# A change to a kernel

A Trainium2 kernel in raw Bass. Each change is traced through the code before it is run; then its result is given, and at the end why.

## The inputs

From the reference program:

~~~python
D_MODEL = 2048
BATCH = 1
SEQ = 256
DEPTH = 1
D_CONV = D_MODEL // 2
CONV_WIDTH = 3
N_HEADS = 16
N_KV_HEADS = 4
HEAD_DIM = 64
D_ATTN = N_HEADS * HEAD_DIM
D_KV = N_KV_HEADS * HEAD_DIM
WINDOW = 128
BLOCK = 128
ROPE_THETA = 10000.0
N_BRANCH = 2
D_FF = 5632
EPS = 1e-6
SPLIT_SIZES = (D_CONV, D_CONV, D_CONV, D_ATTN, D_KV, D_KV, D_MODEL, D_MODEL)
SPLIT_POINTS = tuple(int(p) for p in np.cumsum(SPLIT_SIZES)[:-1])
D_IN_PROJ = int(sum(SPLIT_SIZES))
D_MIX = D_MODEL
CONV_CH = D_MIX // 2
N_Q_HEADS = (D_MIX - CONV_CH) // HEAD_DIM
N_KV_HEADS_2 = 2
GQA_GROUP = N_Q_HEADS // N_KV_HEADS_2
ATTN_CH = N_Q_HEADS * HEAD_DIM
KV_CH = N_KV_HEADS_2 * HEAD_DIM
IN_COLS = 2 * CONV_CH + ATTN_CH + 2 * KV_CH
CONV_K = 31
ROT_DIM = HEAD_DIM // 4
ROPE_THETA_2 = 500000.0
N_KEYS = 128
N_EXPERTS = N_KEYS * N_KEYS
PEER_HEADS = 8
PEER_KEY_DIM = 256
PEER_HALF = PEER_KEY_DIM // 2
PEER_TOPK = 16
PEER_CHUNK = 128
_drawn_inputs = setup_inputs
def setup_inputs(seed=0):
    out = dict(first_inputs(seed))
    for name, value in second_inputs(seed + 1).items():
        if name != "x":
            out[name + "_2"] = value
    return out
def setup_inputs(seed=0):
    import zlib
    import numpy as np
    out = dict(_drawn_inputs(seed))
    spreads = {}
    factors = {'b_gate': 4.656,
     'sink_logits': 8.0,
     'norm1_g_2': 2.89,
     'conv_ln_g_2': 13.504,
     'conv_ln_b_2': 13.058,
     'q_norm_g_2': 7.602,
     'k_norm_g_2': 8.0,
     'attn_sinks_2': 164.902,
     'conv_dw_b_2': 6.001,
     'norm2_g_2': 5.788}
    for name, (base, spread) in spreads.items():
        noise = np.random.default_rng([zlib.crc32(name.encode()), seed]).standard_normal(out[name].shape)
        drawn = base * np.exp(spread * noise) if base else spread * noise
        out[name] = __import__('jax').numpy.asarray(drawn.astype(out[name].dtype))
    for name, factor in factors.items():
        out[name] = (out[name] * factor).astype(out[name].dtype)
    return out
~~~

## The kernel

This version passes the check below. Parts that the changes do not touch are left out, as marked.

~~~python
from contextlib import ExitStack
import numpy as np
import concourse.bass as bass
from concourse import mybir
F32 = mybir.dt.float32
F32R = mybir.dt.float32r
I32 = mybir.dt.int32
U32 = mybir.dt.uint32
ALU = mybir.AluOpType
ACT = mybir.ActivationFunctionType
AX = mybir.AxisListType
D = 2048
S = 256
EPS = 1e-6
NRAW = 5
NHI = 4
LOOK = 3
CONSTS = {}
PARAMS = {}
def _columns(table, sizes):
    at = 0
# ... lines 22 to 29 left out
def constants():
    c = np.zeros((128, N_CONST), np.float32)
    def put(name, a):
        at, n = CONSTS[name]
# ... lines 34 to 46 left out
    put("iota", np.tile(np.arange(16), (128, 1)))
    return c
class Engine:
    def __init__(self, sem):
        self.sem, self.n, self.queue, self.passed = sem, 0, [], {}
    def wait(self, *marks):
        for m in marks:
# ... lines 54 to 59 left out
            if self.passed.get(id(sem), 0) < value:
                self.passed[id(sem)] = value
                self.queue.append(lambda e, sem=sem, value=value: e.wait_ge(sem, value))
    def do(self, fn, *marks):
        self.wait(*marks)
        self.n += 1
        self.queue.append(lambda e: fn(e).then_inc(self.sem, 1))
        return (self.sem, self.n)
    def dma(self, fn, landing, *marks):
        self.wait(*marks)
        landing[1] += 16
        self.queue.append(lambda e: fn(e).then_inc(landing[0], 16))
        return (landing[0], landing[1])
    def run(self, e):
        for step in self.queue:
# ... lines 75 to 79 left out
def _program(nc, a, out, ctx):
    def sem(name):
        return ctx.enter_context(nc.semaphore(name))
    PE, DV, AC, PO, SP = [Engine(sem("s_" + n)) for n in ("pe", "dve", "act", "pool", "sp")]
    base = [16640]
    def at(name, shape, dt=F32, offset=None):
        size = 4 * int(np.prod(shape[1:]))
        if offset is None:
            offset = base[0]
            base[0] += (size + 31) // 32 * 32
            assert base[0] <= 229344, (name, base[0])
        return nc.alloc_sbuf_tensor_at(name, shape, dt, offset=offset)
# ... lines 92 to 95 left out
    SM = at("SM", [128, 256])
    ROT = at("ROT", [128, 12, 16])
    POSI = at("POSI", [128, 2], I32)
    RES = at("RES", [128, 2, D])
    UN = at("UN", [128, 2, D])
    GB = at("GB", [128, D])
# ... lines 102 to 107 left out
    FH = at("FH", [128, 16, S], F32R)
    FL = at("FL", [128, 16, S], F32R)
    arena = base[0]
    def over(name, shape, where, dt=F32):
        return at(name, shape, dt, offset=arena + where)
    K = 1024
# ... lines 114 to 117 left out
    GT = over("GT", [128, 4, S], 30 * K)
    AV = [over(f"AV{i}", [128, 4, S], 4 * K * i) for i in range(2)]
    GV = [over(f"GV{i}", [128, 4, S], 8 * K + 4 * K * i) for i in range(2)]
    GB1 = over("GB1", [128, D], 16 * K)
    QT2 = QT
    KT2 = over("KT2", [128, 2, S], 8 * K)
    V2 = over("V2", [128, 2, 128], 10 * K)
    PT2 = over("PT2", [128, 2, 16, 128], 11 * K)
    Z2 = over("Z2", [128, 2, 1280], 11 * K)
    KD2 = over("KD2", [128, 2, 2, 128], 21 * K)
    HP = over("HP", [128, 8, 286], 27 * K)
    SG = over("SG", [128, 4, S], 36 * K)
    SUB = over("SUB", [128, 2, 16, 128], 0)
# ... lines 131 to 141 stand in the diff
    def const(name):
        o, n = CONSTS[name]
        return CONST[:, o:o + n]
    def par(name, i, n=1):
        o, _ = PARAMS[name]
        return PAR[:, o + i:o + i + n]
    ident = const("ident")
# ... lines 149 to 154 stand in the diff
    l_g = [landing(f"l_g{i}") for i in range(NG)]
# ... lines 156 to 162 stand in the diff
    for dst, src in ((SINK[:, 0, :], rows(a["sinks"][0])), (SINK[:, 1, :], rows(a["sinks"][1])),
                     (QKG[:, 0, :], rows(a["qkg"][0])), (QKG[:, 1, :], rows(a["qkg"][1])),
                     (POSI[:], a["pos"])):
        m_small = PO.dma(lambda e, dst=dst, src=src: e.dma_start(dst, src), l_small)
    units = []
    def add_units(name, groups, width=512):
        w = a[name]
        for g in groups:
            for u in range(w.shape[1]):
                units.append((w[g, u], 2 * width))
    add_units("w_in", [6, 7, 8, 2, 4, 0, 3, 5, 1, 9, 10, 11, 12])
    add_units("w_out_a", range(4))
    for g in range(4):
        add_units("w_in", [13 + g])
        add_units("w_o_attn", [g])
    add_units("w_mix_out", range(4))
    thirds = [range(0, 4), range(4, 8), range(8, 11)]
    for th in thirds:
        for q in th:
            add_units("ffn_w_up", [q, 11 + q])
        for g in range(4):
            for u in range(2 * th[0], 2 * th[-1] + 2):
                units.append((a["ffn_w_down"][g, u], 1024))
# ... lines 186 to 192 stand in the diff
        while len(hi_done) <= min(n, len(units) - 1):
            i = len(hi_done)
            while len(landed) <= min(i + NRAW - 1, len(units) - 1):
                j = len(landed)
                free = [hi_done[j - NRAW], lo_done[j - NRAW]] if j >= NRAW else None
                src, w = units[j]
                landed.append(SP.dma(lambda e, j=j, src=src, w=w: e.dma_start(RAW[:, j % NRAW, 0:w], src),
                                     l_raw[j % NRAW], free))
            w = units[i][1]
            raw, hi, lo = RAW[:, i % NRAW, 0:w], HI[:, i % NHI, 0:w], LO[:, i % NHI, 0:w]
            used = mm_done[i - NHI] if i >= NHI else None
            hi_done.append(AC.do(lambda e, raw=raw, hi=hi: e.activation(hi, raw, ACT.Copy), landed[i], used))
# ... lines 205 to 220 stand in the diff
        pair = groups[0] % 2
# ... lines 222 to 227 stand in the diff
            lo = LO[:, i % NHI, 0:2 * width].rearrange("p (k n) -> p k n", k=2)
            first, last = u == 0, u == nk // 2 - 1
            def fn(e, u=u, hi=hi, lo=lo, first=first, last=last):
                if by_token:
                    for t in range(2):
                        o = banks[t][:, 0:width]
                        for k in range(2):
                            x, y = (z[:, k0 + 2 * u + k, 128 * t:128 * t + 128] for z in (xh, xl))
                            f, l = first and k == 0, last and k == 1
                            e.matmul(o, x, hi[:, k, :], start=f, stop=False, skip_group_check=True)
                            e.matmul(o, x, lo[:, k, :], start=False, stop=False, skip_group_check=True)
                            m = e.matmul(o, y, hi[:, k, :], start=False, stop=l, skip_group_check=True)
                    return m
                for c in range(width // 128):
                    o = banks[c // 2][:, 256 * (c % 2):256 * (c % 2) + 256]
                    for k in range(2):
                        x, y = (z[:, k0 + 2 * u + k, :] for z in (xh, xl))
                        h, w = (z[:, k, 128 * c:128 * c + 128] for z in (hi, lo))
                        f, l = first and k == 0 and c % 2 == 0, last and k == 1 and c % 2 == 1
                        e.matmul(o, h, x, start=f, stop=False, skip_group_check=True)
                        e.matmul(o, h, y, start=False, stop=False, skip_group_check=True)
                        m = e.matmul(o, w, x, start=False, stop=l, skip_group_check=True)
                return m
            mm_done.append(PE.do(fn, hi_done[i], lo_done[i], acc_free[pair] if first else None,
                                 ready(k0 + 2 * u + 1)))
            step()
        return pair, banks, mm_done[-1]
# ... lines 255 to 260 left out
    def rstd(ss, inv_n, v, y, m):
        m1 = DV.do(lambda e: e.tensor_scalar(v, ss, inv_n, EPS, ALU.mult, ALU.add), m)
        m2 = DV.do(lambda e: e.reciprocal(y, v), m1)
        m3 = AC.do(lambda e: e.activation(y, y, ACT.Sqrt), m2)
        m4 = DV.do(lambda e: e.tensor_tensor(ss, y, y, ALU.mult), m3)
        m5 = DV.do(lambda e: e.tensor_tensor(ss, ss, v, ALU.mult), m4)
        m6 = DV.do(lambda e: e.tensor_scalar(ss, ss, -0.5, 1.5, ALU.mult, ALU.add), m5)
        return DV.do(lambda e: e.tensor_tensor(y, y, ss, ALU.mult), m6)
    SSQ = SM[:, 0:8].rearrange("p (t g) -> p t g", t=2)
    m_ssq = [None]
# ... lines 271 to 289 stand in the diff
                def fn(e, q=q, t=t, b=b):
                    for j in range(4):
# ... lines 292 to 298 stand in the diff
                ml = DV.do(lambda e, h=h, l=l, src=src: e.tensor_tensor(l, src, h.bitcast(F32), ALU.subtract), mh)
                t_free[i] = [mh, ml]
# ... lines 301 to 307 stand in the diff
        return [mh, ml]
    def two(b):
        return b.rearrange("p (c s) -> p c s", c=2)
    def attention(nkv, q_tok, k_tok, v_tok, qt_, kt_, sc, pt, mask, sink, at0, m_in, res_box):
        per = 8 // nkv
        m_q, m_k = [], []
        for t in range(2):
            for g in range(2):
                i, b, fr = spare()
                def fn(e, t=t, g=g, b=b):
# ... lines 318 to 323 left out
                t_free[i] = AC.do(lambda e, b=b, d=d: e.activation(
                    d, b.rearrange("p (k s) -> p k s", k=4), ACT.Copy, scale=0.125), m)
                m_q.append(t_free[i])
                yield
            i, b, fr = spare()
            def fn(e, t=t, b=b):
                for j in range(nkv):
                    m = e.transpose(b[:, 128 * j:128 * j + 128], k_tok[:, t, j, :], ident)
                return m
            m_turn = PE.do(fn, fr, m_in)
            d = kt_[:, 0:nkv, 128 * t:128 * t + 128]
            t_free[i] = DV.do(lambda e, b=b, d=d: e.tensor_copy(
                d, b[:, 0:128 * nkv].rearrange("p (k s) -> p k s", k=nkv)), m_turn)
            m_k.append(t_free[i])
            yield
        s4 = sc.rearrange("p (h r) k -> p h r k", r=2)
        m_pt_read = None
        for qt in range(2):
            m_s = []
            for hh in range(4):
                for r in range(2):
                    i, b, fr = spare()
                    def fn(e, hh=hh, r=r, b=b, qt=qt):
                        for j in range(2):
# ... lines 348 to 355 left out
                    mk = mask[:, 256 * qt:256 * qt + 256].unsqueeze(1).to_broadcast([128, 2, 256])
# ... lines 357 to 360 left out
            mx, ng, es, rsum, rd = (SM[:, 32 + 16 * j:48 + 16 * j] for j in range(5))
            m = DV.do(lambda e: e.tensor_reduce(mx, sc, AX.X, ALU.max), m_s)
            m = DV.do(lambda e: e.tensor_tensor(mx, mx, sink, ALU.max), m, m_small)
            m_ng = DV.do(lambda e: e.tensor_scalar(ng, mx, -1.0, None, ALU.mult), m)
            m = DV.do(lambda e: e.tensor_tensor(es, sink, mx, ALU.subtract), m)
            yield
            m_es = AC.do(lambda e: e.activation(es, es, ACT.Exp), m)
            for h in range(16):
                m_p = AC.do(lambda e, h=h: e.activation(sc[:, h, :], sc[:, h, :], ACT.Exp, bias=ng[:, h:h + 1],
                                                        accum_out=rsum[:, h:h + 1]), m_ng)
                if h % 2:
                    yield
            m = DV.do(lambda e: e.tensor_tensor(rd, rsum, es, ALU.add), m_p, m_es)
# ... lines 374 to 383 stand in the diff
                    i, b, fr = spare()
                    def fn(e, g=g, kb=kb, b=b):
                        for j in range(4):
                            m = e.transpose(b[:, 128 * j:128 * j + 128], sc[:, 4 * g + j, 128 * kb:128 * kb + 128],
                                            ident)
                        return m
                    m = PE.do(fn, fr, m_n[g])
                    d = pt[:, kb, 4 * g:4 * g + 4, :]
                    src = b.rearrange("p (k s) -> p k s", k=4)
                    if kb:
                        t_free[i] = AC.do(lambda e, d=d, src=src: e.activation(d, src, ACT.Copy), m, m_pt_read)
# ... lines 395 to 400 left out
            for half in range(2):
                i, b, fr = spare()
                def fn(e, half=half, b=b):
# ... lines 404 to 414 left out
                m = PE.do(fn, fr, m_t)
                m_pt_read = m
                h, l = (z[:, at0 + 4 * half:at0 + 4 * half + 4, 128 * qt:128 * qt + 128] for z in (FH, FL))
                sp = split(h, l, b.rearrange("p (k s) -> p k s", k=4), m, res_box.get("dst_free"))
                t_free[i] = sp
                done += sp
# ... lines 421 to 430 stand in the diff
    turn = un[:, 3072:3584]
    cosv, sinv = (const(n).rearrange("p (t c) -> p t c", t=2) for n in ("cos", "sin"))
    m_rope = []
    def rope(dst, src, t, nh, m):
        c = cosv[:, t, :].unsqueeze(1).to_broadcast([128, nh, 64])
        s = sinv[:, t, :].unsqueeze(1)
        w = turn[:, 0:64 * nh].rearrange("p (h d) -> p h d", d=64)
        before = m_rope[-1] if m_rope else None
        m1 = DV.do(lambda e: e.tensor_tensor(dst, src, c, ALU.mult), m, m_un_read)
        m2 = DV.do(lambda e: e.tensor_tensor(w[:, :, 0:32], src[:, :, 32:64],
                                             s[:, :, 0:32].to_broadcast([128, nh, 32]), ALU.mult), before)
# ... lines 442 to 445 left out
    for g in range(2):
        pair, banks, m = product(True, 16, XH, XL, x_ready)
        free = []
        for t in range(2):
            r, _ = rope(q_tok[:, t, 512 * g:512 * g + 512].rearrange("p (h d) -> p h d", d=64),
                        banks[t].rearrange("p (h d) -> p h d", d=64), t, 8, m)
            free.append(r)
        acc_free[pair] = free
    pair, banks, m = product(True, 16, XH, XL, x_ready)
    free = []
    for t in range(2):
        r, w = rope(k_tok[:, t, :, 0:64], banks[t][:, 0:256].rearrange("p (h d) -> p h d", d=64), t, 4, m)
        m_rope.append(DV.do(lambda e, t=t: e.tensor_copy(k_tok[:, t, :, 64:128], k_tok[:, t, :, 0:64]), w))
        free += [r, AC.do(lambda e, t=t, b=banks[t]: e.activation(V1[:, t, :], b[:, 256:512], ACT.Copy), m, r)]
    acc_free[pair] = free
    box1 = {"sc_free": m_un}
# ... lines 462 to 465 left out
    CT = GB[:, 0:1024].rearrange("p (c s) -> p c s", c=4)
    PR = GB[:, 1024:2048].rearrange("p (c s) -> p c s", c=4)
    def taps(dst, src, w, c, m):
        ma = DV.do(lambda e: e.scalar_tensor_tensor(out=dst[:, 1:S], in0=src[:, 0:S - 1], scalar=par(w, 3 * c),
# ... lines 470 to 473 left out
    m_y = m_gb_read
    for half in range(2):
        pair, banks, m = product(False, 16, XH, XL, x_ready)
        acc_free[pair] = m_ct = [AC.do(lambda e, i=i, b=banks[i]: e.activation(CT[:, 2 * i:2 * i + 2, :], two(b),
                                                                              ACT.Copy), m, m_y) for i in range(2)]
        pair, banks, m = product(False, 16, XH, XL, x_ready)
        acc_free[pair] = m_pr = [DV.do(lambda e, i=i, b=banks[i]: e.tensor_tensor(
            PR[:, 2 * i:2 * i + 2, :], two(b), CT[:, 2 * i:2 * i + 2, :], ALU.mult), m, m_ct, m_y) for i in range(2)]
        m_cv = []
        for c in range(4):
            ct = 4 * half + c
            m1 = AC.do(lambda e, c=c, ct=ct: e.activation(CT[:, c, :], PR[:, c, :], ACT.Copy,
                                                          scale=par("cw1", 3 * ct + 1)), m_pr, m_par)
            m_cv.append(taps(CT[:, c, :], PR[:, c, :], "cw1", ct, m1))
        pair, banks, m = product(False, 16, XH, XL, x_ready)
        acc_free[pair] = m_b = [DV.do(lambda e, i=i, b=banks[i]: e.tensor_tensor(
            CT[:, 2 * i:2 * i + 2, :], two(b), CT[:, 2 * i:2 * i + 2, :], ALU.mult), m, m_cv) for i in range(2)]
        h, l = (z[:, 8 + 4 * half:12 + 4 * half, :] for z in (FH, FL))
        m_y = split(h, l, CT, m_b)
        y_conv.append(m_y)
    m_gb = SP.dma(lambda e: e.dma_start(GB[:], rows(a["norms"][1])), l_gb, m_y)
# ... lines 495 to 500 left out
        pair, banks, m = product(False, 16, XH, XL, x_ready)
        acc_free[pair] = gate(GA[:, 4 * g:4 * g + 4, :], g, banks, m, 0)
# ... lines 503 to 505 left out
        pair, banks, m = product(False, 8, FH, FL, lambda k: y_conv[(k - 8) // 4], k0=8)
        acc_free[pair] = [DV.do(lambda e, i=i, b=banks[i], d=GA[:, 4 * g + 2 * i:4 * g + 2 * i + 2, :]:
                                e.tensor_tensor(d, two(b), d, ALU.mult), m, m_ga[g]) for i in range(2)]
# ... lines 509 to 512 left out
    for g in range(4):
        pair, banks, m = product(False, 16, XH, XL, x_ready)
        m_g = gate(GT[:], g, banks, m, 16, m_gt)
        acc_free[pair] = m_g
        if g == 3:
            m_x_read = m
        if g == 0:
            flush()
            m_x = SP.dma(lambda e: e.dma_start(RES[:], xin), l_x, box1["sc_free"])
        pair, banks, m = product(False, 8, FH, FL, lambda k: [box1[0], box1[1]])
        m_1 = [DV.do(lambda e, i=i, b=banks[i]: e.tensor_tensor(GT[:, 2 * i:2 * i + 2, :], two(b),
                                                                GT[:, 2 * i:2 * i + 2, :], ALU.mult), m, m_g)
               for i in range(2)]
        acc_free[pair] = m_1
        d = GA[:, 4 * g:4 * g + 4, :]
        m_gt = DV.do(lambda e, d=d: e.tensor_tensor(d, d, GT[:], ALU.add), m_1, m_ya[g])
        m_yb.append(m_gt)
        if g == 3:
            for j in range(4):
# ... lines 532 to 537 stand in the diff
            d = RES[:, t, 512 * g:512 * g + 512]
# ... lines 539 to 564 stand in the diff
    for n, th in enumerate(thirds):
# ... lines 566 to 592 stand in the diff
    C2 = float(np.float32(TWO_PI - C1))
    C3 = float(np.float32(TWO_PI - C1 - C2))
    MAGIC = 12582912.0
    m = DV.do(lambda e: e.tensor_copy(SM[:, 14:16], POSI[:]), m_small)
    for t in range(2):
        m = DV.do(lambda e, t=t: e.tensor_scalar(rot[0][:, t, :], const("invf"), SM[:, 14 + t:15 + t], None,
                                                 ALU.mult), m, m_const)
    m = DV.do(lambda e: e.tensor_scalar(rot[1], rot[0], 1.0 / TWO_PI, None, ALU.mult), m)
    m = DV.do(lambda e: e.tensor_scalar(rot[1], rot[1], MAGIC, None, ALU.add), m)
    m = DV.do(lambda e: e.tensor_scalar(rot[1], rot[1], MAGIC, None, ALU.subtract), m)
# ... lines 603 to 609 left out
    PI_ = 3.1415925
    m1 = DV.do(lambda e: e.tensor_scalar(rot[0], rot[0], PI_, -PI_, ALU.min, ALU.max), m)
# ... lines 612 to 617 left out
    for g in range(3):
        w = 512 if g < 2 else 256
        pair, banks, m = product(True, 16, XH, XL, x_ready, width=w)
        free = []
# ... lines 622 to 627 left out
        acc_free[pair] = free
    m_bi_read = free
    m_qk = []
    for t in range(2):
        z = Z2[:, t, 0:1152].rearrange("p (h d) -> p h d", d=64)
        sq = un[:, 2048 * t:2048 * t + 1152]
        ss, v, y = (SM[:, 112 + 20 * (3 * t + i):112 + 20 * (3 * t + i) + 18] for i in range(3))
# ... lines 635 to 646 left out
        ms = [DV.do(lambda e, o=o, r=r, f=f: e.tensor_tensor(o, r, f, ALU.mult), m, m_sin, m_cos)
              for o, r, f in ((w4[0], r1, c), (w4[1], r2, s), (w4[2], r2, c), (w4[3], r1, s))]
        m1 = DV.do(lambda e, r1=r1, w4=w4: e.tensor_tensor(r1, w4[0], w4[1], ALU.subtract), ms)
        m2 = DV.do(lambda e, r2=r2, w4=w4: e.tensor_tensor(r2, w4[2], w4[3], ALU.add), ms)
        kz = Z2[:, t, 1024:1152].rearrange("p (k d) -> p k d", k=2)
        m3 = [DV.do(lambda e, t=t, j=j, kz=kz: e.tensor_copy(KD2[:, t, :, 64 * j:64 * j + 64], kz), m1, m2)
              for j in range(2)]
        m4 = AC.do(lambda e, t=t: e.activation(V2[:, t, :], Z2[:, t, 1152:1280], ACT.Copy), z_done[t])
        m_qk += [m1, m2, m3, m4]
    box2 = {"sc_free": m_qk, "dst_free": m_down}
# ... lines 657 to 675 stand in the diff
        acc_free[pair] = m_sg = [AC.do(lambda e, c=c, half=half, banks=banks: e.activation(
            SG[:, c, :], two(banks[c // 2])[:, c % 2, :], ACT.Sigmoid, bias=par("b2", 8 + 4 * half + c)), m, m_h,
            arena_free) for c in range(4)]
        pair, banks, m = product(False, 16, XH, XL, x_ready)
        m_h = [DV.do(lambda e, c=c, half=half, banks=banks: e.scalar_tensor_tensor(
# ... lines 681 to 688 stand in the diff
    HV = HP[:].rearrange("p c s -> p (c s)")[:, 0:2048].rearrange("p (c s) -> p c s", c=8)
    def summed(o, src):
        def fn(e):
            for c in range(8):
                m = e.matmul(o, const("mean"), src[:, c, :], start=c == 0, stop=c == 7)
            return m
        return fn
    m = PE.do(summed(mu, CV), fr, m_cv)
    m = DV.do(lambda e: e.tensor_tensor(CV, CV, mu.unsqueeze(1).to_broadcast([128, 8, S]), ALU.subtract), m)
    t_free[i] = m_c = m
    m = AC.do(lambda e: e.activation(HV, CV, ACT.Square), m)
    i, b, fr = spare()
    var = b[:, 0:S]
    m = PE.do(summed(var, HV), fr, m)
    vv, yy = SG[:, 0, :], SG[:, 1, :]
    m = DV.do(lambda e: e.tensor_copy(SG[:, 2, :], var), m)
    t_free[i] = m
    m = rstd(SG[:, 2, :], 1.0, vv, yy, m)
    m = DV.do(lambda e: e.tensor_tensor(CV, CV, yy.unsqueeze(1).to_broadcast([128, 8, S]), ALU.mult), m)
    conv_ready = []
    for half in range(2):
        ms = [AC.do(lambda e, c=c: e.activation(HV[:, c, :], CV[:, c, :], ACT.Silu, bias=par("lnb", c),
# ... lines 711 to 727 stand in the diff
        acc_free[pair] = m_qh = [AC.do(lambda e, i=i, qh=qh, b=banks[i]: e.activation(
            qh[:, 2 * i:2 * i + 2, :], two(b), ACT.Copy), m, qh_free[g % 2], box2["pt_read"], conv_ready)
            for i in range(2)]
        for t in range(2):
            i, b, fr = spare()
            def fn(e, g=g, t=t, b=b, qh=qh):
                for j in range(4):
                    m = e.matmul(b[:, 128 * j:128 * j + 128], qh[:, j, 128 * t:128 * t + 128], KEYT[:, 4 * g + j, :],
                                 start=True, stop=True, skip_group_check=True)
                return m
            m = PE.do(fn, fr, m_qh, m_keys)
            qh_free[g % 2] = m
            d = SUB[:, t, 4 * g:4 * g + 4, :]
# ... lines 741 to 826 stand in the diff
            in_offset=bass.IndirectOffsetOnAxis(ap=idx, axis=0)), l_g[i % NG], free, chosen[t])
# ... lines 828 to 834 stand in the diff
            tb, tt, ss_ = order[len(queued)]
            if chosen[tt] is None:
                flush()
            queued.append(gather({"u": "peer_u", "v": "peer_v"}[tb], tt, ss_))
        slot, m_g = queued[n]
        row = G[:, slot, :]
        if tab == "u":
            if s == 0:
                m_xp = DV.do(lambda e, t=t: e.tensor_copy(XP, UN[:, t, :]), m_un, m_mm_end, m_sub, m_last)
            row_done.append(DV.do(lambda e, t=t, s=s, row=row: e.tensor_tensor_reduce(
                row, row, XP, 1.0, 0.0, ALU.mult, ALU.add, hid[:, t, s:s + 1]), m_g, m_xp))
            if s == 127:
                m = AC.do(lambda e, t=t: e.activation(hid[:, t, :], hid[:, t, :], ACT.Gelu), row_done[-1])
                m_a = DV.do(lambda e, t=t: e.tensor_tensor(hid[:, t, :], hid[:, t, :], TK[:, t, 0:128], ALU.mult), m,
# ... lines 849 to 861 left out
    SP.wait(m_st)
    block = ctx.enter_context(nc.Block())
    @block.sync
    def _(e):
        SP.run(e)
    @block.gpsimd
    def _(e):
        PO.run(e)
    @block.scalar
    def _(e):
        AC.run(e)
    @block.vector
    def _(e):
        DV.run(e)
    @block.tensor
    def _(e):
# ... lines 878 to 928 left out
~~~

## The check

Each version is built for the chip and then run in the instruction-level simulator with its race detector on. The run must end, and the outputs must be finite and agree with the reference within bounds. A version can fail by a data race, a semaphore race, a deadlock, NaN or inf, wrong values, a read of memory that it has not written, or a refusal by the build. The simulator fills memory that was never written with NaN and refuses most reads of bytes that still belong to an earlier tile. The race detector takes semaphore waits and drains, with what follows from them, as order. Queue order serves between TensorE's matmuls and transposes, except in the row-tile case below; on another engine it does not order a compute instruction's write after an earlier compute instruction's read, whatever the distance. It also counts as data races, when nothing orders them, two engines on one PSUM bank and 32-partition quadrant, reads included; two matmuls from different row tiles of one tiling mode into one bank and quadrant; and two Pool instructions in which different Q7 cores both read or both write the same 16 partitions, the cores being counted from each operand's start partition. A wait on an engine's compute instruction covers its earlier compute instructions. Most reads of SBUF or PSUM bytes last written under another tensor's name are refused, padding included.

## Change 1, to the kernel above

~~~diff
--- before.py
+++ after.py
@@ -131,11 +131,12 @@
     KEYT = over("KEYT", [128, 16, 128], 16 * K)
     QH = [over(f"QH{i}", [128, 4, S], 24 * K + 4 * K * i) for i in range(2)]
     CAND = GB[:].rearrange("p (h i k) -> p h i k", i=16, k=16)
-    CANE = over("CANE", [128, 8, 16, 16], 32 * K)
+    CANE = over("CANE", [128, 2, 16, 16], 32 * K)
     assert arena + 40 * K <= 229344, arena
     NG = (arena - ring0) // (8 * K)
     G = at("G", [128, NG, D], offset=ring0)
-    TK = at("TK", [128, 2, 1152], offset=arena + 16 * K)
+    TK = at("TK", [128, 3, 384], offset=arena + 32 * K + 2 * K)
+    HID = at("HID", [128, 2, 128], offset=arena + 16 * K)
     PS = ctx.enter_context(nc.psum_tensor("PS", [128, 4096], F32))
     def bank(i):
         return PS[:, 512 * i:512 * i + 512]
@@ -149,6 +150,7 @@
     def landing(name):
         return [sem(name), 0]
     l_x = landing("l_x")
+    l_xt = [landing(f"l_x{t}") for t in range(2)]
     l_const, l_par, l_small, l_gb, l_gb1, l_keys, l_out = [landing("l_" + n) for n in
                                                       ("const", "par", "small", "gb", "gb1", "keys", "out")]
     l_raw = [landing(f"l_raw{i}") for i in range(NRAW)]
@@ -156,7 +158,7 @@
     def rows(v, n=128):
         return v.partition_broadcast(n)
     xin = a["x"].rearrange("(t p) d -> p t d", p=128)
-    m_x = SP.dma(lambda e: e.dma_start(RES[:], xin), l_x)
+    m_x = [SP.dma(lambda e, t=t: e.dma_start(RES[:, t, :], xin[:, t, :]), l_xt[t]) for t in range(2)]
     m_const = SP.dma(lambda e: e.dma_start(CONST[:], a["consts"]), l_const)
     m_gb = SP.dma(lambda e: e.dma_start(GB[:], rows(a["norms"][0])), l_gb)
     m_par = PO.dma(lambda e: e.dma_start(PAR[:], a["params"]), l_par)
@@ -186,7 +188,9 @@
     add_units("w_in_2q", [0, 1])
     add_units("w_in_2kv", [0], 256)
     add_units("w_in_2c", [2, 0, 3, 1])
-    add_units("w_out_2", range(4))
+    for u0 in (4, 0):
+        for g in range(4):
+            units.extend((a["w_out_2"][g, u0 + u], 1024) for u in range(4))
     add_units("peer_w_q", range(4))
     landed, hi_done, lo_done, mm_done = [], [], [], []
     def prepare(n):
@@ -205,16 +209,26 @@
             lo_done.append(DV.do(lambda e, raw=raw, hi=hi, lo=lo: e.tensor_tensor(
                 lo, raw, hi.bitcast(F32), ALU.subtract), hi_done[i], landed[i], used))
     background = []
-    def step():
-        while background:
+    evacuations = []
+    rate = [1]
+    def advance(gens):
+        while gens:
             try:
-                next(background[0])
+                next(gens[0])
                 return
             except StopIteration:
-                background.pop(0)
+                gens.pop(0)
+    def step():
+        advance(evacuations)
+        for _ in range(rate[0]):
+            advance(background)
+    def settle():
+        while evacuations:
+            advance(evacuations)
     def flush():
+        settle()
         while background:
-            step()
+            advance(background)
     groups = [0]
     acc_free = [None, None]
     def product(by_token, nk, xh, xl, ready, k0=0, width=512):
@@ -222,6 +236,8 @@
         groups[0] += 1
         banks = [bank(2 * pair), bank(2 * pair + 1)]
         for u in range(nk // 2):
+            if u == 3:
+                settle()
             i = len(mm_done)
             prepare(i + LOOK)
             hi = HI[:, i % NHI, 0:2 * width].rearrange("p (k n) -> p k n", k=2)
@@ -271,19 +287,27 @@
     def squares(src, t, g, junk, *m):
         m_ssq[0] = AC.do(lambda e: e.activation(junk, src, ACT.Square, accum_out=SSQ[:, t, g:g + 1]), *m)
         return m_ssq[0]
-    def normed(parts, gb, m_g, dst, *free):
+    def scale_of(parts, m):
         ss, v, y = SM[:, 8:10], SM[:, 10:12], SM[:, 12:14]
         if parts > 1:
-            m = DV.do(lambda e: e.tensor_reduce(ss, SSQ[:, :, 0:parts], AX.X, ALU.add), m_ssq[0])
+            m = DV.do(lambda e: e.tensor_reduce(ss, SSQ[:, :, 0:parts], AX.X, ALU.add), m)
         else:
-            m = DV.do(lambda e: e.tensor_copy(ss, SSQ[:, :, 0]), m_ssq[0])
-        m = rstd(ss, 1.0 / D, v, y, m)
-        return [DV.do(lambda e, t=t: e.scalar_tensor_tensor(out=dst[:, t, :], in0=RES[:, t, :], scalar=y[:, t:t + 1],
-                                                            in1=gb, op0=ALU.mult, op1=ALU.mult), m, m_g, *free)
-                for t in range(2)]
-    def turned(m_un, free):
-        marks, reads = [], []
+            m = DV.do(lambda e: e.tensor_copy(ss, SSQ[:, :, 0]), m)
+        return y, rstd(ss, 1.0 / D, v, y, m)
+    def scaled(dst, y, gb, q, t, *m):
+        c = slice(512 * q, 512 * q + 512)
+        return DV.do(lambda e: e.scalar_tensor_tensor(out=dst[:, t, c], in0=RES[:, t, c], scalar=y[:, t:t + 1],
+                                                      in1=gb[:, c], op0=ALU.mult, op1=ALU.mult), *m)
+    def normed(parts, gb, m_g, free):
+        y, m_y = scale_of(parts, m_ssq[0])
+        m_un, marks, reads = {}, [], []
+        def scale(q):
+            for t in range(2):
+                m_un[q, t] = scaled(UN, y, gb, q, t, m_y, m_g)
+        scale(0)
         for q in range(4):
+            if q < 3:
+                scale(q + 1)
             got = []
             for t in range(2):
                 i, b, fr = spare()
@@ -292,7 +316,7 @@
                         c = 128 * (4 * q + j)
                         m = e.transpose(b[:, 128 * j:128 * j + 128], UN[:, t, c:c + 128], ident)
                     return m
-                m = PE.do(fn, m_un[t], fr, m_const)
+                m = PE.do(fn, m_un[q, t], fr, m_const)
                 src = b.rearrange("p (k s) -> p k s", k=4)
                 h, l = (z[:, 4 * q:4 * q + 4, 128 * t:128 * t + 128] for z in (XH, XL))
                 mh = AC.do(lambda e, h=h, src=src: e.activation(h, src, ACT.Copy), m, free)
@@ -301,7 +325,7 @@
                 got += [mh, ml]
                 reads.append(m)
             marks.append(got)
-        return (lambda k: marks[k // 4]), reads[-1]
+        return (lambda k: marks[k // 4]), m_un[3, 1], reads[-1]
     def split(dh, dl, src, *m):
         mh = AC.do(lambda e: e.activation(dh, src, ACT.Copy), *m)
         ml = DV.do(lambda e: e.tensor_tensor(dl, src, dh.bitcast(F32), ALU.subtract), mh, *m)
@@ -374,10 +398,12 @@
             m = DV.do(lambda e: e.reciprocal(rd, rd), m)
             m_n = []
             for g in range(4):
-                d = sc[:, 4 * g:4 * g + 4, :]
-                r_ = rd[:, 4 * g:4 * g + 4].unsqueeze(2).to_broadcast([128, 4, 256])
-                m_n.append(DV.do(lambda e, d=d, r_=r_: e.tensor_tensor(d, d, r_, ALU.mult), m))
+                for h in range(4 * g, 4 * g + 4):
+                    m_h = AC.do(lambda e, h=h: e.activation(sc[:, h, :], sc[:, h, :], ACT.Copy,
+                                                            scale=rd[:, h:h + 1]), m)
+                m_n.append(m_h)
                 yield
+            yield
             m_t = []
             for g in range(4):
                 for kb in range(2):
@@ -421,10 +447,10 @@
                 yield
             res_box[qt] = done
         res_box["pt_read"] = m_pt_read
-    m_sq = [squares(RES[:, t, :], t, 0, UN[:, t, :], m_x) for t in range(2)]
-    m_un = normed(1, GB[:], m_gb, UN, m_sq)
+    for t in range(2):
+        squares(RES[:, t, :], t, 0, UN[:, t, :], m_x[t])
+    x_ready, m_un, m_un_read = normed(1, GB, m_gb, None)
     m_gb_read = m_un
-    x_ready, m_un_read = turned(m_un, None)
     un = UN[:].rearrange("p t d -> p (t d)")
     q_tok = un[:, 0:2048].rearrange("p (t c) -> p t c", t=2)
     k_tok = un[:, 2048:3072].rearrange("p (t k c) -> p t k c", t=2, k=4)
@@ -532,6 +558,7 @@
                 mix_ready[j] = split(XH[:, 4 * j:4 * j + 4, :], XL[:, 4 * j:4 * j + 4, :],
                                      GA[:, 4 * j:4 * j + 4, :], m_x_read, m_yb[j])
     m_y_read = mm_done[-1]
+    un_free = [box1["pt_read"]]
     def residual(banks, m, g, last, *more):
         marks = []
         for t in range(2):
@@ -539,26 +566,28 @@
             r = DV.do(lambda e, d=d, b=banks[t]: e.tensor_tensor(d, b, d, ALU.add), m, *more)
             marks.append(r)
             if last:
-                squares(d, t, g, UN[:, t, 512 * g:512 * g + 512], r, box1["pt_read"])
+                squares(d, t, g, UN[:, t, 512 * g:512 * g + 512], r, un_free)
         return marks
     for g in range(4):
         pair, banks, m = product(True, 16, XH, XL, lambda k: mix_ready[k // 4])
         acc_free[pair] = residual(banks, m, g, True, m_x)
     m_x_read = mm_done[-1]
-    m_un = normed(4, GB[:], m_gb, UN, m_ssq[0])
+    x_ready, m_un, m_un_read = normed(4, GB, m_gb, m_x_read)
     m_gb = SP.dma(lambda e: e.dma_start(GB[:], rows(a["norms"][2])), l_gb, m_un)
-    x_ready, m_un_read = turned(m_un, m_x_read)
+    un_free.append(m_un_read)
     m_gb1 = SP.dma(lambda e: e.dma_start(GB1[:], rows(a["norms"][3])), l_gb1, mix_ready)
-    def centred(dst, banks, c0, m, *free):
+    def centred(pair, dst, banks, c0, m, free, then):
         marks = []
+        acc_free[pair] = marks
         for b in range(2):
             srcs = [(c, two(banks[b])[:, c % 2, :]) for c in (2 * b, 2 * b + 1)]
             for c, src in srcs:
                 m1 = AC.do(lambda e, c=c, src=src: e.activation(dst[:, c, :], src, ACT.Identity,
                                                                 bias=par("fb", c0 + c),
-                                                                scale=par("fw", 3 * (c0 + c) + 1)), m, *free)
+                                                                scale=par("fw", 3 * (c0 + c) + 1)), m, free)
             marks += [taps(dst[:, c, :], src, "fw", c0 + c, m1) for c, src in srcs]
-        return marks
+            yield
+        then(marks)
     ff_free = [mix_ready, mix_ready]
     m_down = m_y_read
     n_ff = 0
@@ -566,27 +595,30 @@
         act_ready = []
         for q in th:
             av, gv = AV[n_ff % 2], GV[n_ff % 2]
+            silu = []
+            def first(m, av=av, silu=silu):
+                silu.append(AC.do(lambda e: e.activation(av[:], av[:], ACT.Silu), m))
+            def second(m, av=av, gv=gv, silu=silu, j=4 * (q - th[0]), i=n_ff % 2, act_ready=act_ready, m_down=m_down):
+                m = DV.do(lambda e: e.tensor_tensor(gv[:], gv[:], av[:], ALU.mult), m, silu[0])
+                ff_free[i] = split(FH[:, j:j + 4, :], FL[:, j:j + 4, :], gv[:], m, m_down)
+                act_ready.append(ff_free[i])
             pair, banks, m = product(False, 16, XH, XL, x_ready)
-            acc_free[pair] = m_a = centred(av, banks, 4 * q, m, ff_free[n_ff % 2])
-            m_a = AC.do(lambda e, av=av: e.activation(av[:], av[:], ACT.Silu), m_a)
+            evacuations.append(centred(pair, av, banks, 4 * q, m, ff_free[n_ff % 2], first))
             pair, banks, m = product(False, 16, XH, XL, x_ready)
-            acc_free[pair] = m_v = centred(gv, banks, 44 + 4 * q, m, ff_free[n_ff % 2])
-            m_v = DV.do(lambda e, av=av, gv=gv: e.tensor_tensor(gv[:], gv[:], av[:], ALU.mult), m_v, m_a)
-            j = 4 * (q - th[0])
-            sp = split(FH[:, j:j + 4, :], FL[:, j:j + 4, :], gv[:], m_v, m_down)
-            ff_free[n_ff % 2] = sp
-            act_ready.append(sp)
+            evacuations.append(centred(pair, gv, banks, 44 + 4 * q, m, ff_free[n_ff % 2], second))
             n_ff += 1
         for g in range(4):
             pair, banks, m = product(True, 4 * len(th), FH, FL, lambda k: act_ready[k // 4])
             acc_free[pair] = residual(banks, m, g, n == 2, m_un)
         m_down = mm_done[-1]
     m_x_read = m_down
-    m_res = normed(4, GB[:], m_gb, RES, m_ssq[0])
-    m_sq = [squares(RES[:, t, :], t, 0, UN[:, t, :], m_res[t], m_un_read) for t in range(2)]
-    m_un = normed(1, GB1[:], m_gb1, UN, m_sq)
+    y1, m = scale_of(4, m_ssq[0])
+    for q in range(4):
+        for t in range(2):
+            m_res = scaled(RES, y1, GB, q, t, m, m_gb)
+            squares(RES[:, t, 512 * q:512 * q + 512], t, q, UN[:, t, 512 * q:512 * q + 512], m_res)
     m_bi = SP.dma(lambda e: e.dma_start(GB[:, 0:1280], rows(a["b_qkv_2"])), l_gb, m_res)
-    x_ready, m_un_read = turned(m_un, m_x_read)
+    x_ready, m_un, m_un_read = normed(4, GB1, m_gb1, m_x_read)
     rot = [ROT[:, i, :].rearrange("p (t f) -> p t f", t=2) for i in range(12)]
     TWO_PI = 2.0 * np.pi
     C1 = 6.28125
@@ -657,19 +689,31 @@
     sc2 = UN[:].rearrange("p t (h k) -> p (t h) k", k=256)
     background.append(attention(2, Z2[:, :, 0:1024], KD2, V2, QT2, KT2, sc2, PT2, const("mask2"), SINK[:, 1, :], 8,
                                 m_qk, box2))
+    rate[0] = 2
     CV = GB[:].rearrange("p (c s) -> p c s", c=8)
     m_pad = DV.do(lambda e: e.memset(HP[:, :, 0:30], 0.0), arena_free)
     m_cv = [None] * 8
-    def causal(half, m_h):
-        for c in range(4 * half, 4 * half + 4):
+    def causal(cs, m_h):
+        for c in cs:
             m_cv[c] = DV.do(lambda e, c=c: e.tensor_scalar(CV[:, c, :], HP[:, c, 0:S], par("cw2", 31 * c),
                                                            par("cb2", c), ALU.mult, ALU.add), m_h, m_pad, m_bi_read)
-            for k in range(1, 31):
+        for k in range(1, 31):
+            for c in cs:
                 m_cv[c] = DV.do(lambda e, c=c, k=k: e.scalar_tensor_tensor(
                     out=CV[:, c, :], in0=HP[:, c, k:k + S], scalar=par("cw2", 31 * c + k), in1=CV[:, c, :],
                     op0=ALU.mult, op1=ALU.add), m_cv[c])
-                if k % 3 == 0:
-                    yield
+            if k % 2 == 0:
+                yield
+    def causal_pool(c, m_h):
+        w = [const("mask1")[:, 0:S], const("mask1")[:, S:2 * S]]
+        m_cv[c] = PO.do(lambda e: e.tensor_scalar(CV[:, c, :], HP[:, c, 0:S], par("cw2", 31 * c), par("cb2", c),
+                                                  ALU.mult, ALU.add), m_h, m_pad, m_bi_read, box1[1])
+        for k in range(1, 31):
+            mk = PO.do(lambda e, k=k: e.tensor_scalar(w[k % 2], HP[:, c, k:k + S], par("cw2", 31 * c + k), 0.0,
+                                                      ALU.mult, ALU.add), pool_sum[k % 2])
+            m_cv[c] = pool_sum[k % 2] = PO.do(lambda e, k=k: e.tensor_tensor(CV[:, c, :], CV[:, c, :], w[k % 2],
+                                                                            ALU.add), mk, m_cv[c])
+    pool_sum = [None, None]
     m_h = None
     for half in range(2):
         pair, banks, m = product(False, 16, XH, XL, x_ready)
@@ -681,8 +725,22 @@
             out=HP[:, 4 * half + c, 30:286], in0=two(banks[c // 2])[:, c % 2, :], scalar=par("b2", 4 * half + c),
             in1=SG[:, c, :], op0=ALU.add, op1=ALU.mult), m, m_sg) for c in range(4)]
         acc_free[pair] = m_h
-        background.append(causal(half, m_h))
+        if half == 0:
+            causal_pool(0, m_h)
+            causal_pool(1, m_h)
+            background.append(causal([2, 3], m_h))
+        else:
+            causal_pool(4, m_h)
+            background.append(causal([5, 6, 7], m_h))
     m_x_read = mm_done[-1]
+    while 1 not in box2:
+        step()
+    box1["pt_read"] = box2["sc_free"]
+    un_free.append(box2["sc_free"])
+    rate[0] = 1
+    for g in range(4):
+        pair, banks, m = product(True, 8, FH, FL, lambda k: [box2[0], box2[1]], k0=8)
+        acc_free[pair] = residual(banks, m, g, False, m_res)
     flush()
     i, b, fr = spare()
     mu = b[:, 0:S]
@@ -711,17 +769,74 @@
                                                 scale=par("lng", c)), m) for c in range(4 * half, 4 * half + 4)]
         conv_ready.append(split(FH[:, 4 * half:4 * half + 4, :], FL[:, 4 * half:4 * half + 4, :],
                                 HV[:, 4 * half:4 * half + 4, :], ms, m_down))
-    ready2 = conv_ready + [[box2[0], box2[1]]] * 2
     m_gb = SP.dma(lambda e: e.dma_start(GB[:], rows(a["norms"][4])), l_gb, ms)
     m_keys = SP.dma(lambda e: e.dma_start(KEYT[:], a["keys"]), l_keys, box2["pt_read"], ms)
-    box1["pt_read"] = box2["sc_free"]
     for g in range(4):
-        pair, banks, m = product(True, 16, FH, FL, lambda k: ready2[k // 4])
+        pair, banks, m = product(True, 8, FH, FL, lambda k: conv_ready[k // 4])
         acc_free[pair] = residual(banks, m, g, True, m_res)
-    m_un = normed(4, GB[:], m_gb, UN, m_ssq[0])
-    x_ready, m_un_read = turned(m_un, m_x_read)
+    x_ready, m_un, m_un_read = normed(4, GB, m_gb, m_x_read)
+    NEG = -3.0e38
+    chosen = [None, None]
+    def best(v, idx, s, m):
+        m = DV.do(lambda e: e.max(v[:, 0:8], s), m)
+        ma = DV.do(lambda e: e.max_index(idx[:, 0:8], v[:, 0:8], s), m)
+        m = DV.do(lambda e: e.match_replace(s, v[:, 0:8], s, NEG), m, ma)
+        m = DV.do(lambda e: e.max(v[:, 8:16], s), m)
+        return DV.do(lambda e: e.max_index(idx[:, 8:16], v[:, 8:16], s), m, ma)
+    last_choice = [None]
+    def choose(t, g):
+        T = TK[:, t, :]
+        dd = T[:, 32 * g:32 * g + 32].rearrange("p (h k) -> p h k", k=16)
+        ex = T[:, 128 + 32 * g:160 + 32 * g].bitcast(I32)
+        W = TK[:, 2, :]
+        v16, i16, f16 = W[:, 0:64], W[:, 64:128].bitcast(U32), W[:, 128:192]
+        vals, cidx, sel = W[:, 192:224], W[:, 224:256].bitcast(U32), W[:, 256:288].bitcast(U32)
+        self_, both, sm = W[:, 288:320], W[:, 320:352], W[:, 352:354]
+        f4 = f16.rearrange("p (h s k) -> p h s k", s=2, k=16)
+        before = last_choice[0]
+        m_i = []
+        for i in range(4):
+            m_i.append(best(v16[:, 16 * i:16 * i + 16], i16[:, 16 * i:16 * i + 16], SUB[:, t, 4 * g + i, :],
+                            [m_sub[t][g], before, m_un]))
+            yield
+        m = DV.do(lambda e: e.tensor_copy(f16, i16), m_i)
+        sh = [128, 16, 16]
+        ms = []
+        for h in range(2):
+            cand = CAND[:, h]
+            m_c = DV.do(lambda e, h=h, cand=cand: e.tensor_tensor(
+                cand, v16[:, 32 * h:32 * h + 16].unsqueeze(2).to_broadcast(sh),
+                v16[:, 32 * h + 16:32 * h + 32].unsqueeze(1).to_broadcast(sh), ALU.add), m_i)
+            ms.append(best(vals[:, 16 * h:16 * h + 16], cidx[:, 16 * h:16 * h + 16],
+                           cand.rearrange("p i k -> p (i k)"), m_c))
+            yield
+        v2 = vals.rearrange("p (h k) -> p h k", k=16)
+        m1 = DV.do(lambda e: e.tensor_tensor(dd, v2, v2[:, :, 0:1].to_broadcast([128, 2, 16]), ALU.subtract), ms)
+        m_e = AC.do(lambda e: e.activation(dd, dd, ACT.Exp), m1)
+        for p, (op, n) in enumerate(((ALU.logical_shift_right, 4), (ALU.bitwise_and, 15))):
+            m1 = DV.do(lambda e, op=op, n=n: e.tensor_scalar(sel, cidx, n, None, op), ms, m1)
+            m1 = DV.do(lambda e: e.tensor_copy(self_, sel), m1)
+            w = self_.unsqueeze(2).to_broadcast([128, 32, 16])
+            io = const("iota").unsqueeze(1).to_broadcast([128, 32, 16])
+            c3 = CANE[:].rearrange("p h k m -> p (h k) m")
+            m1 = DV.do(lambda e, w=w, io=io, c3=c3: e.tensor_tensor(c3, io, w, ALU.is_equal), m1)
+            m1 = DV.do(lambda e, p=p: e.tensor_tensor(CANE[:], CANE[:], f4[:, :, p, :].unsqueeze(2).to_broadcast(
+                [128, 2, 16, 16]), ALU.mult), m1, m)
+            dst = both if p == 0 else self_
+            m1 = DV.do(lambda e, dst=dst, c3=c3: e.tensor_reduce(dst, c3, AX.X, ALU.add), m1)
+            yield
+        m1 = DV.do(lambda e: e.scalar_tensor_tensor(out=both, in0=both, scalar=128.0, in1=self_, op0=ALU.mult,
+                                                    op1=ALU.add), m1)
+        m_x2 = DV.do(lambda e: e.tensor_copy(ex, both), m1)
+        m1 = DV.do(lambda e: e.tensor_reduce(sm, dd, AX.X, ALU.add), m_e)
+        m1 = DV.do(lambda e: e.reciprocal(sm, sm), m1)
+        m_gate = DV.do(lambda e: e.tensor_tensor(dd, dd, sm.unsqueeze(2).to_broadcast([128, 2, 16]), ALU.mult), m1)
+        last_choice[0] = [m_x2, m_gate]
+        if g == 3:
+            chosen[t] = [m_x2, m_gate]
     m_sub = [[], []]
     qh_free = [None, None]
+    rate[0] = 1
     for g in range(4):
         pair, banks, m = product(False, 16, XH, XL, x_ready)
         qh = QH[g % 2]
@@ -741,86 +856,22 @@
             t_free[i] = DV.do(lambda e, b=b, d=d: e.tensor_copy(d, b.rearrange("p (k s) -> p k s", k=4)), m,
                               conv_ready, box2["pt_read"], box2[1])
             m_sub[t].append(t_free[i])
+        if g < 3:
+            background.append(choose(0, g))
     m_keys_read = m
     m_mm_end = mm_done[-1]
     assert len(mm_done) == len(units)
-    NEG = -3.0e38
-    chosen = [None, None]
-    def choose(t):
-        T = TK[:, t, :]
-        v16 = T[:, 0:256].rearrange("p (i k) -> p i k", k=16)
-        i16 = T[:, 256:512].bitcast(U32).rearrange("p (i k) -> p i k", k=16)
-        f16 = T[:, 512:768].rearrange("p (i k) -> p i k", k=16)
-        vals = T[:, 768:896].rearrange("p (h k) -> p h k", k=16)
-        cidx = T[:, 896:1024].bitcast(U32)
-        ex = T[:, 1024:1152].bitcast(I32)
-        m_i = []
-        def best(v, idx, s, m):
-            m = DV.do(lambda e: e.max(v[:, 0:8], s), m, m_keys_read)
-            ma = DV.do(lambda e: e.max_index(idx[:, 0:8], v[:, 0:8], s), m)
-            m = DV.do(lambda e: e.match_replace(s, v[:, 0:8], s, NEG), m, ma)
-            m = DV.do(lambda e: e.max(v[:, 8:16], s), m)
-            return DV.do(lambda e: e.max_index(idx[:, 8:16], v[:, 8:16], s), m, ma)
-        for i in range(16):
-            m_i.append(best(v16[:, i, :], i16[:, i, :], SUB[:, t, i, :], m_sub[t]))
-            yield
-        m = DV.do(lambda e: e.tensor_copy(f16, i16), m_i)
-        vv = T[:, 0:256].rearrange("p (h s k) -> p h s k", s=2, k=16)
-        ff = T[:, 512:768].rearrange("p (h s k) -> p h s k", s=2, k=16)
-        sh = [128, 8, 16, 16]
-        before = chosen[0] if t else None
-        m_c = DV.do(lambda e: e.tensor_tensor(CAND, vv[:, :, 0, :].unsqueeze(3).to_broadcast(sh),
-                                              vv[:, :, 1, :].unsqueeze(2).to_broadcast(sh), ALU.add), m_i, before, m_un)
-        yield
-        ms = []
-        for h in range(8):
-            ms.append(best(vals[:, h, :], cidx[:, 16 * h:16 * h + 16],
-                           CAND[:, h, :, :].rearrange("p i k -> p (i k)"), m_c))
-            yield
-        dd = T[:, 0:128].rearrange("p (h k) -> p h k", k=16)
-        m1 = DV.do(lambda e: e.tensor_tensor(dd, vals, vals[:, :, 0:1].to_broadcast([128, 8, 16]), ALU.subtract),
-                   ms, m_c)
-        m1 = AC.do(lambda e: e.activation(dd, dd, ACT.Exp), m1)
-        sm = SM[:, 16:24]
-        m1 = DV.do(lambda e: e.tensor_reduce(sm, dd, AX.X, ALU.add), m1)
-        m1 = DV.do(lambda e: e.reciprocal(sm, sm), m1)
-        m_gate = DV.do(lambda e: e.tensor_tensor(dd, dd, sm.unsqueeze(2).to_broadcast([128, 8, 16]), ALU.mult), m1)
-        yield
-        both = T[:, 128:256]
-        halves = []
-        for p, (op, n) in enumerate(((ALU.logical_shift_right, 4), (ALU.bitwise_and, 15))):
-            sel = T[:, 256:384].bitcast(U32)
-            self_ = T[:, 384:512]
-            m1 = DV.do(lambda e, op=op, n=n, sel=sel: e.tensor_scalar(sel, cidx, n, None, op), ms, m, halves)
-            m1 = DV.do(lambda e, sel=sel, self_=self_: e.tensor_copy(self_, sel), m1)
-            w = self_.rearrange("p (h k) -> p h k", k=16).unsqueeze(3).to_broadcast(sh)
-            io = const("iota").unsqueeze(1)
-            for h in range(8):
-                m1 = DV.do(lambda e, h=h, w=w, io=io: e.tensor_tensor(CANE[:, h], io.to_broadcast([128, 16, 16]),
-                                                                      w[:, h], ALU.is_equal), m1)
-                if h % 2:
-                    yield
-            m1 = DV.do(lambda e, p=p: e.tensor_tensor(CANE[:], CANE[:], ff[:, :, p, :].unsqueeze(2).to_broadcast(sh),
-                                                      ALU.mult), m1)
-            dst = both if p == 0 else T[:, 384:512]
-            m1 = DV.do(lambda e, dst=dst: e.tensor_reduce(dst.rearrange("p (h k) -> p h k", k=16), CANE[:], AX.X,
-                                                          ALU.add), m1)
-            halves = [m1]
-            yield
-        m1 = DV.do(lambda e: e.scalar_tensor_tensor(out=both, in0=both, scalar=128.0, in1=T[:, 384:512],
-                                                    op0=ALU.mult, op1=ALU.add), m1)
-        m1 = DV.do(lambda e: e.tensor_copy(ex, both), m1)
-        chosen[t] = [m1, m_gate]
-    for _ in choose(0):
-        pass
-    background.append(choose(1))
+    flush()
+    background.append(choose(0, 3))
+    flush()
+    background.extend(choose(1, g) for g in range(4))
     XP, YP = PS[:, 0:2048], PS[:, 2048:4096]
     row_done = []
     n_row = [0]
     def gather(table, t, s):
         i = n_row[0]
         n_row[0] += 1
-        idx = TK[:, t, 1024 + s:1025 + s].bitcast(I32)
+        idx = TK[:, t, 128 + s:129 + s].bitcast(I32)
         free = row_done[i - NG] if i >= NG else [m_mm_end, m_keys_read, chosen[0]]
         return i % NG, PO.dma(lambda e: e.indirect_dma_start(
             out=G[:, i % NG, :], out_offset=None, in_=a[table],
@@ -828,7 +879,7 @@
     order = [(tab, t, s) for t in range(2) for tab in ("u", "v") for s in range(128)]
     queued = []
     m_xp = m_out = None
-    hid = at("HID", [128, 2, 128], offset=arena + 16 * K + 2 * 1152 * 4)
+    hid = HID
     m_last = None
     for n, (tab, t, s) in enumerate(order):
         while len(queued) <= min(n + NG - 1, len(order) - 1):
~~~

### Trace

1. Hunks in order.
 - Layout: CANE shrinks to 2 KiB at arena+32K; TK is [128,3,384] at +34K; HID [128,2,128] moves to +16K.
 - Input: x is loaded by two DMAs on `l_xt`.
 - `w_out_2` units are reordered, the u0=4 halves first.
 - `evacuations`, `rate`, `settle` and a settle at `u == 3` are added.
 - `normed` is split by quarters and absorbs `turned`.
 - The attention normalisation moves to ScalarE.
 - `un_free` replaces one mark; `centred` becomes a generator.
 - The third norm squares RES by quarters.
 - Three conv channels go to Pool, with scratch in `mask1`.
 - The output projection is done in two passes over `w_out_2`.
 - `choose` works per group.

2. Space. TK is 3*384*4 = 4608 bytes, so 34K to 38.5K, under the asserted 40K. CANE is 32K–34K, and QH ends at 32K. HID is 16K–17K, over KEYT. Does a KEYT read outlive the first HID write? HID is first written by `tensor_tensor_reduce`, after `m_xp`, which waits `m_sub`; each `m_sub` copy waits its key matmul. Closed. TK and CANE lie over HP/HV and SG. `choose` first waits `m_sub[t][g]`, which leads through `m_qh` to `conv_ready`, after the last HV use; the SG work precedes that too.

3. Start. `squares(RES[:, t, :], ..., m_x[t])` puts both landings in ScalarE's waits. `scaled` waits `m_y`, which follows the last square, so both the RES read and the overwrite of UN junk are ordered. `m_un[3, 1]` is the last VectorE scale and stands for all of them. `l_x` now first counts at the reload, to 16, its only use.

4. `normed` loop: scale(0), then q=0 issues scale(1) and transposes quarter 0; q=2 issues scale(3); q=3 none. Each transpose waits `m_un[q, t]`. XH waits `free`, and XL waits `mh` behind it. GB passed without `[:]` is sliced as `gb[:, c]`. No cycle: VectorE's scale never waits a later copy.

5. Evacuations. After product N, its generator is queued. In product N+1, the steps after u=0, 1, 2 issue bank 0, bank 1, then `then(marks)`; `settle()` at u=3 takes any rest. Product N+2, the next on that pair, reads `acc_free[pair]`, the same list that `marks +=` filled. Does ScalarE read a bank beside VectorE? `taps` gets `m1`, which after the inner loop is the second of that bank's two activations, so both ScalarE reads are over.

6. Down projection: with len(th)=3, `act_ready[1]` is looked up at u=2 and was appended in the previous product; `act_ready[2]` is looked up at u=4, after the settle. With len 4 the last is at u=6. `silu[0]` exists, since the list is FIFO. `ff_free[n_ff % 2]` at creation is from q-2, already settled. A ScalarE deadlock? Evacuations wait for nothing later than product N, and N+1's operands for its first units are queued ahead. None.

7. Attention: `activation(sc[:, h, :], ..., scale=rd[:, h:h + 1])` waits the reciprocal. `rd` at qt=1 is rewritten by a VectorE add waiting `m_p`, a ScalarE exp queued after the qt=0 copies, and a wait on an engine's compute instruction covers its earlier compute instructions. Transposes wait `m_n[g]`, the last of four ScalarE copies.

8. Third norm: `scaled(RES, ...)` in place waits the scale, which follows the last square. New squares wait `m_res`, so the junk in UN and SSQ are rewritten after their old users. Is the dropped `m_un_read` missing? The n==2 residual squares waited `un_free`, which holds it, on the same ScalarE queue, and the new chain follows from those squares. The GB reload waits the last `m_res`, covering all eight scales.

9. Pool. w[0], w[1] are the two 256-column halves of `mask1`. The first Pool instruction waits `box1[1]`, the end of attention 1, whose score reads of the mask precede it. k=1 writes w[1], waiting on None; k=2 writes w[0]; k=3 writes w[1] after `pool_sum[1]`, the k=1 sum; k=30 uses w[0]. For the next channel k=1 waits the k=29 sum and k=2 the k=30 sum. The sum waits `mk` and the older `m_cv[c]`, evaluated before assignment. Every Pool operand is in SBUF and starts at partition 0, so cores keep their own partitions. The Trainium skill warns that successive Pool instructions are no barrier; the explicit waits are present. Does HV overwrite HP too early? Square waits VectorE's subtraction, after PE's wait on all `m_cv`.
 CV[4], columns 1024–1279, lies inside the bias load, released by `m_bi_read`. CV[5:8] is written by VectorE, also after `m_bi_read`, which is after the bias DMA and `m_res`.

10. Two passes. Units: u0=4, g 0..3, u 0..3, consumed by `k0=8`, nk=8, reading FH tiles 8–15; then u0=0 with tiles 0–7. The weights match. `while 1 not in box2: step()` guarantees the marks; `pt_read` is set in the same resume. Residual g in pass two re-reads RES: its matmul waited `acc_free[pair]`, for g=0 that of pass-one g=2, which covers pass-one g=0. Products with conv then wait `conv_ready[k // 4]`, k up to 7. `m_x_read` is taken after the last XH product. The squares wait `un_free` with attention 2's `sc_free`.

11. `choose(t, g)`: W offsets end at 354 of 384. The first max waits `[m_sub[t][g], before, m_un]`; `last_choice[0]` is set at the end of the preceding generator, which FIFO order finishes first. `m_x2` and `m_gate` come after all W, CAND and CANE reads. The expert ids land at 128+32g+16h+k, matching `128 + s`; the gates at 32g+16h+k match `TK[:, t, 0:128]`. For p=1 `sel` waits the p=0 reduce; `self_` is rewritten after its is_equal read. Shapes [128,32,16] against CANE [128,2,16,16] agree. `m_keys_read` was dropped from `best`: TK no longer lies on KEYT, so nothing is lost. The nested None in that list depends on `wait`, whose lines are left out.

12. Gathers: t=0 indices wait `chosen[0]`, set at g=3 after the flush. `choose(1, g)` writes TK rows 1 and 2, SUB, CANE and GB, disjoint from G, HID and row 0. `chosen[1]` is set by the `step()` calls of the t=0 rows, before the first t=1 gather is queued; the flush is only a guard.

13. Weighing: no printed place fails. The riskiest access is Pool's use of `mask1` and of CV beside VectorE, closed by `m_bi_read, box1[1]` and the wait on every `m_cv`. What remains is left-out code, chiefly `wait` and the mask table. The forecast is a pass.

Verdict before the run: it passes the check (chance of passing: 80 in 100).

### Result

The version passed the check.

## Why change 1 passed

A near version failed with a data race:

~~~text
RaceCondition: Single-core race (core 0)
WRITE(PT2_78) without proper synchronization with prior op READ(KD2_80) which is Pool instruction #58, but this WRITE is only synchronized with Pool instructions through #4.
Prior Instruction I-1939 :  PL TensorTensor wait:S[s_pool]>=46 out=[dt.float32@GB_58_set:[[2048, 128], [1, 256]]] in=[dt.float32@GB_58_set:[[2048, 128], [1, 256]], dt.float32@KD2_80_set+256:[[512, 128], [1, 256]]] op=AluOpType.add  update:S[s_pool]++1
Current Instruction I-6281 : ACT Activation wait:S[s_pe]>=615 out=[dt.float32@PT2_78_set+2560:[[4096, 128], [1, 512]]] in=[dt.float32@PS_set+2560:[[4096, 128], [1, 512]], 0, 1, 0] func=ActivationFunctionType.Copy  update:S[s_act]++1
~~~

From that version to this one:

~~~diff
--- before.py
+++ after.py
@@ -361,5 +361,4 @@
             m_k.append(t_free[i])
             yield
-        res_box["tok_read"] = m_turn
         s4 = sc.rearrange("p (h r) k -> p h r k", r=2)
         m_pt_read = None
@@ -707,8 +706,7 @@
                 yield
     def causal_pool(c, m_h):
-        w = KD2[:].rearrange("p t k c -> p (t k c)")
-        w = [w[:, 0:S], w[:, S:2 * S]]
+        w = [const("mask1")[:, 0:S], const("mask1")[:, S:2 * S]]
         m_cv[c] = PO.do(lambda e: e.tensor_scalar(CV[:, c, :], HP[:, c, 0:S], par("cw2", 31 * c), par("cb2", c),
-                                                  ALU.mult, ALU.add), m_h, m_pad, m_bi_read, box2["tok_read"])
+                                                  ALU.mult, ALU.add), m_h, m_pad, m_bi_read, box1[1])
         for k in range(1, 31):
             mk = PO.do(lambda e, k=k: e.tensor_scalar(w[k % 2], HP[:, c, k:k + S], par("cw2", 31 * c + k), 0.0,
@@ -729,6 +727,4 @@
         acc_free[pair] = m_h
         if half == 0:
-            while "tok_read" not in box2:
-                step()
             causal_pool(0, m_h)
             causal_pool(1, m_h)
~~~

The likeliest break is the Pool convolution's scratch. `causal_pool` writes and reads `w` while attention 2 runs in the background, so `w` must lie where nothing live is written until the Pool sums finish. Here `w` is the two 256-column halves of `mask1`. Attention 2 uses `mask2`, and the first Pool instruction waits `box1[1]`, the end of attention 1, which was the user of that mask.

The near version put `w` in KD2. Its wait, `box2["tok_read"]`, is the mark of the last K transpose, so it orders Pool's first write after PE's reads of KD2. It does nothing for what comes later: PT2 starts at 11K and spans 16 KiB, so KD2 at 21K lies inside it. Attention 2's ScalarE copy to PT2+2560 (`kb` 1, `g` 1; 10 KiB into PT2) covers exactly KD2's 512 columns. The message names the pair: Pool TensorTensor I-1939, instruction #58, reading KD2+256, and ACT Activation I-6281, synchronised with Pool only through #4.

The deciding rule is the check's: a write after another engine's read needs a wait that covers that read. The architecture page likewise says that engines meet only through semaphores.

On a chip. No chip run of this version is shown, and a pass in the simulator leaves that open.

The trace in hindsight. Step 9 decided it, by tracing `w`, `pool_sum` and `box1[1]`; step 13 ranks the same access first.

One false step. Step 6 says `act_ready[1]` "was appended in the previous product". With three groups, its `second` runs during the third group's first product, two before the down projection's first. It is still in time.

Step 9's mask reads, step 10's `sc_free` and step 11's nested None rest on left-out lines. The pass settles these for the simulator only.

To carry over. When scratch for a slow engine is placed in a buffer thought dead, check every tensor laid over those bytes for later writers as well as the buffer's last reader, and find the wait that orders each.
